# A change to a kernel

A Trainium2 kernel in raw Bass. Each change is traced through the code before it is run; then its result is given, and at the end why.

## The inputs

From the reference program:

~~~python
D_MODEL = 1024
BATCH = 1
SEQ = 512
DEPTH = 1
DN_HEADS = 4
DN_HEAD_DIM = 128
DN_WIDTH = DN_HEADS * DN_HEAD_DIM
DN_CONV = 5
DN_CHUNK = 64
N_DIR = 2
SWA_Q_HEADS = 8
SWA_KV_HEADS = 2
SWA_HEAD_DIM = 64
SWA_WIDTH = SWA_Q_HEADS * SWA_HEAD_DIM
SWA_KV_WIDTH = SWA_KV_HEADS * SWA_HEAD_DIM
WINDOW = 128
BLOCK = 128
ROPE_THETA = 10000.0
EPS = 1e-6
MIX_WIDTH = DN_WIDTH + SWA_WIDTH
SPLITS = (DN_WIDTH, DN_WIDTH, DN_WIDTH, DN_WIDTH, N_DIR * DN_HEADS, N_DIR * DN_HEADS,
          SWA_WIDTH, SWA_KV_WIDTH, SWA_KV_WIDTH, SWA_WIDTH)
IN_WIDTH = 4 * DN_WIDTH + 2 * N_DIR * DN_HEADS + 2 * SWA_WIDTH + 2 * SWA_KV_WIDTH
MIX_WIDTH_2 = D_MODEL
ATT_WIDTH = MIX_WIDTH_2 // 2
GMLP_WIDTH = MIX_WIDTH_2 - ATT_WIDTH
ATT_HEAD_DIM = 64
N_ATT_HEADS = ATT_WIDTH // ATT_HEAD_DIM
N_GMLP_GROUPS = 8
GMLP_GROUP_DIM = GMLP_WIDTH // N_GMLP_GROUPS
CHUNK = 128
Q_BLOCK = 128
D_FF = 2816
CONV_WIDTH = 3
Q_END = ATT_WIDTH
K_END = 2 * ATT_WIDTH
V_END = 3 * ATT_WIDTH
def setup_inputs(seed=0):
    out = dict(first_inputs(seed))
    for name, value in second_inputs(seed + 1).items():
        if name != "x":
            out[name + "_2"] = value
    return out
def setup_inputs(seed=0):
    import zlib
    import numpy as np
    out = dict(_drawn_inputs(seed))
    spreads = {}
    factors = {'norm_w': 3.627,
     'dn_out_norm_w': 5.81,
     'swa_q_norm_w': 8.0,
     'swa_k_norm_w': 8.0,
     'swa_sinks': 8.0,
     'norm_mix_g_2': 3.922,
     'gmlp_norm_g_2': 31.745,
     'norm_ffn_g_2': 13.064,
     'conv_b_2': 27.709,
     'norm_final_g_2': 21.596,
     'b_spatial_2': 4.2,
     'b_forget_2': 3.957}
    for name, (base, spread) in spreads.items():
        noise = np.random.default_rng([zlib.crc32(name.encode()), seed]).standard_normal(out[name].shape)
        drawn = base * np.exp(spread * noise) if base else spread * noise
        out[name] = __import__('jax').numpy.asarray(drawn.astype(out[name].dtype))
    for name, factor in factors.items():
        out[name] = (out[name] * factor).astype(out[name].dtype)
    return out
~~~

## The kernel

This version passes the check below. Parts that the changes do not touch are left out, as marked.

~~~python
import math
import numpy as np
import concourse.bass as bass
from concourse import mybir
F32 = mybir.dt.float32
F32R = mybir.dt.float32r
BF16 = mybir.dt.bfloat16
ALU = mybir.AluOpType
ACT = mybir.ActivationFunctionType
AX = mybir.AxisListType
KB = 1024
BASE = 16512
# ... lines 13 to 114 left out
class Mark:
# ... lines 116 to 118 left out
    def up(self, key):
        self.n += 1
        assert self.value.setdefault(key, self.n) == self.n, (self.sem.name, key)
        return self.sem
    def at(self, key):
        return self.sem, self.value.get(key, 1)
# ... lines 125 to 127 left out
    def wait_ge(self, sem, value):
        if self.seen.get(sem.name, 0) < value:
            self.seen[sem.name] = value
            self.e.wait_ge(sem, value)
class Ring:
    def __init__(self, emptied, held, at):
        self.emptied, self.held, self.at = emptied, held, at
    def over(self, ids):
        self.ids, self.i = list(ids), 0
    def take(self, key, by, hold=False):
        while self.ids[self.i % len(self.ids)] in self.held:
# ... lines 139 to 141 left out
        assert key not in self.at, key
        self.at[key] = (b, self.emptied[b])
# ... lines 144 to 148 left out
def program(nc, x, wflat, cfd, ppd, prd, wsd, tbd, seld, out):
    psum = [nc.alloc_psum_tensor(f"bank{i}", [128, 512], F32) for i in range(8)]
    def sb(name, shape, dt, kb):
        return nc.alloc_sbuf_tensor_at(name, shape, dt, offset=BASE + int(round(kb * KB)))
    NS = 4
    RAW = [sb(f"raw{i}", [128, 1024], F32, 4 * i) for i in range(NS)]
    WH = [sb(f"wh{i}", [128, 1024], F32R, 16 + 4 * i) for i in range(NS)]
    WL = [sb(f"wl{i}", [128, 1024], F32R, 32 + 4 * i) for i in range(NS)]
    C0 = 48
    CT = sb("consts", [128, NCF], F32, C0)
    PT_ = sb("pparams", [128, NPP], F32, C0 + 12)
    RT = sb("rparams", [128, NPR], F32, C0 + 13.125)
    GAIN = sb("gain", [128, 1024], F32, C0 + 16.25)
    NUb = sb("nub", [128, 128], BF16, C0 + 20.25)
    NLb = sb("nlb", [128, 128], BF16, C0 + 20.5)
    IDb = sb("idb", [128, 128], BF16, C0 + 20.75)
    CE = sb("ceps", [128, 2], F32, C0 + 22.5)
    small_at = [C0 + 22.625]
    def small(name, cols, shape=None):
        t = sb(name, shape or [128, cols], F32, small_at[0])
        small_at[0] += ((cols * 4 + 31) // 32 * 32) / KB
        assert small_at[0] <= C0 + 28
        return t
    Z0 = C0 + 28
    def zb(name, shape, dt, kb):
        n = 1
        for s in shape[1:]:
            n *= s
        assert kb + n * (2 if dt == BF16 else 4) / KB <= 131.8, name
        return sb(name, shape, dt, Z0 + kb)
    def cf(name, i=0):
        a, w = CF[name]
        return CT[:, a + 128 * i:a + 128 * (i + 1)] if name == "LM" else CT[:, a:a + w]
    def pp(name, i=0, n=1, parts=128):
        a, _ = PP[name]
        return PT_[0:parts, a + i:a + i + n]
    def pr(name):
        a, w = PR[name]
        return RT[:, a:a + w]
    eps = CE[:, 0:1]
    XH = zb("xh", [128, 8, 512], F32R, 0)
    XL = zb("xl", [128, 8, 512], F32R, 16)
    H = zb("h", [128, 4, 1024], F32, 32)
    XS1 = zb("xs1", [128, 4, 1024], F32, 88)
    QK = zb("qk", [128, 8, 512], F32, 48)
    VC = zb("vc", [128, 4, 512], F32, 64)
    KT = [zb(f"kt{c}", [128, 512], F32, (12, 14, 16, 18)[c]) for c in range(4)]
    VT = [zb(f"vt{c}", [128, 512], F32, (28, 30, 0, 2)[c]) for c in range(4)]
    SL8 = [zb(f"sl{j}", [128, 512], F32, 32 + 2 * j) for j in range(8)]
    MIX = zb("mix", [128, 4, 1024], F32, 88)
    SWR = zb("swr", [128, 4, 640], F32, 104)
    SV = zb("sv", [128, 4, 128], F32, 114)
# ... lines 201 to 207 stand in the diff
    LNQ = small("lnq", 1)
    g4 = lambda name: small(name, 32, [128, 2, 4, 4])
    BETA, NBETA, NGC, GG, SPA, SPB, GC, GL, EG, EGL, EL, BEG = (g4(n) for n in (
        "beta", "nbeta", "ngc", "gg", "spa", "spb", "gc", "gl", "eg", "egl", "el", "beg"))
    EA = small("ea", 8)
    NSINK = small("nsink", 8)
    SSQ = small("ssq", 40, [128, 4, 10])
    RO = small("ro", 16, [128, 4, 4])
    MX = small("mx", 32, [128, 4, 8])
    DEN = small("den", 32, [128, 4, 8])
    ES = small("es", 32, [128, 4, 8])
    LT = small("lt", 32, [128, 4, 8])
    VSS = small("vss", 32, [128, 4, 8])
    MX2 = small("mx2", 32, [128, 4, 8])
    DN2 = small("dn2", 32, [128, 4, 8])
    SF = small("sf", 12, [128, 4, 3])
    MP = [zb(f"mp{c}", [128, 2, 512], F32, (72, 4, 8, 76)[c]) for c in range(4)]
    AT = [zb(f"at{c}", [128, 2, 512], F32, (80, 20, 24, 84)[c]) for c in range(4)]
    def work(i, *at):
        at = dict(zip(("XF", "DD", "MR", "DT"), at))
        put = lambda n, m, dt: [at[m][0](f"{n.lower()}{i}{d}", [128, 512], dt, at[m][1][d]) for d in range(2)]
        W = {n: put(n, n, F32R) for n in at}
        W.update({n: put(n, m, F32) for n, m in (("EE", "XF"), ("MB", "DT"))})
        return W
# ... lines 232 to 242 stand in the diff
            dict(VB=zb("vb1", [128, 512], F32, 42), KB_=zb("kb1", [128, 512], F32, 44), KD=zb("kd1", [128, 512], F32, 46),
                 NW=zb("nw1", [128, 512], F32, 64), VN=zb("vn1", [128, 512], F32, 66), S=zb("s1", [128, 512], F32, 124))]
    WS = zb("ws", [128, 8, 128], F32, 104)
    TB = zb("tb", [128, 896], F32, 108)
    SELF = zb("self", [96, 1024], F32, 112)
    SEL = zb("sel", [96, 8, 128], BF16, 116)
    XS2 = zb("xs2", [128, 4, 1024], F32, 48)
    QK2 = zb("qk2", [128, 8, 512], F32, 48)
    V2 = zb("v2", [128, 4, 512], F32, 64)
    U2 = zb("u2", [128, 4, 512], F32, 72)
    VG = zb("vg", [128, 4, 512], F32, 80)
    MIX2 = zb("mix2", [128, 4, 1024], F32, 88)
    LF = zb("lf", [8, 512], F32, 118)
    LG = zb("lg", [8, 512], F32, 120)
    VSQ = [zb(f"vsq{i}", [128, 512], F32, 118 + 2 * i) for i in range(2)]
    C3 = zb("c3", [96, 512], BF16, 122)
    P2 = [zb(f"p2{i}", [128, 512], F32, 123 + 2 * i) for i in range(2)]
    P2T = [zb(f"p2t{i}", [128, 512], F32, 127 + 2 * i) for i in range(2)]
    XS3 = zb("xs3", [128, 4, 1024], F32, 92)
    AC = zb("ac", [128, 22, 512], F32, 48)
    TA = [zb(f"ta{i}", [128, 512], F32, 92 + 2 * i) for i in range(2)]
    TGG = [zb(f"tgg{i}", [128, 512], F32, 96 + 2 * i) for i in range(2)]
    AH = [zb(f"ah{i}", [128, 512], F32R, 108 + 2 * i) for i in range(4)]
    AL = [zb(f"al{i}", [128, 512], F32R, 116 + 2 * i) for i in range(4)]
    OUT = zb("outt", [128, 4, 1024], F32, 0)
    xv = x.rearrange("b (t p) d -> (b p) t d", p=128)
    ov = out.rearrange("b (t p) d -> (b p) t d", p=128)
    sem = lambda name: nc.alloc_semaphore(name)
    s_ident, s_const, s_params, s_gain = sem("s_ident"), sem("s_const"), sem("s_params"), sem("s_gain")
    s_x = [sem(f"s_x{i}") for i in range(4)]
    s_xagain, s_b2 = sem("s_xagain"), sem("s_b2")
    s_w = [sem(f"s_w{i}") for i in range(NS)]
    s_out = [sem("s_out0"), sem("s_out1")]
    marks = []
    def mark(name):
        marks.append(Mark(nc, name))
        return marks[-1]
    const_set = mark("const_set")
    w_hi, w_lo, dense = mark("w_hi"), mark("w_lo"), mark("dense")
    norm_a, norm_v = mark("norm_a"), mark("norm_v")
    turned, x_hi, x_lo = mark("turned"), mark("x_hi"), mark("x_lo")
    conv_a, conv_v, conv_s = mark("conv_a"), mark("conv_v"), mark("conv_s")
    qk_p, qk_a, qk_v, qk_g = mark("qk_p"), mark("qk_a"), mark("qk_v"), mark("qk_g")
    tok_p, tok_a = mark("tok_p"), mark("tok_a")
    gate_p, gate_a, gate_v = mark("gate_p"), mark("gate_a"), mark("gate_v")
    rope_p, rope_a, rope_v, rope_g = mark("rope_p"), mark("rope_a"), mark("rope_v"), mark("rope_g")
    proj = mark("proj")
    inv_p, inv_a, inv_v, inv_g = mark("inv_p"), mark("inv_a"), mark("inv_v"), mark("inv_g")
    scan_p, scan_a, scan_v, scan_g = mark("scan_p"), mark("scan_a"), mark("scan_v"), mark("scan_g")
    swa_p, swa_a, swa_v, swa_g = mark("swa_p"), mark("swa_a"), mark("swa_v"), mark("swa_g")
# ... lines 293 to 304 left out
    U_KV, U_Q, U_CH, U_SZ = 0, 4, 8, 20
    U_Z, U_OUT, U_V2, U_F, U_QK2, U_U2, U_OUT2, U_UP, U_DOWN = 24, 28, 36, 40, 41, 49, 57, 65, 109
# ... lines 307 to 317 left out
    BANK = {}
    emptied = [None] * 8
    held = set()
    G, BI = Ring(emptied, held, BANK), Ring(emptied, held, BANK)
# ... lines 322 to 324 left out
    def w_ahead(u):
        u = min(u, last_split[0], NU - 1)
        while issued[1] <= u:
            while issued[0] < min(issued[1] + NS, NU):
# ... lines 329 to 332 left out
        while issued[0] < min(issued[1] + NS, NU):
            do("load", issued[0])
            issued[0] += 1
    def split(which, tb, half):
        G.take((which, tb, half), (x_lo, (which, tb, half)))
        do("split", which, tb, half)
    def step(g, n=1):
        for _ in range(n):
            if next(g, "end") == "end":
                return False
        return True
    def in_turn(*gs):
        for g in gs:
            yield from g
    def tok(u0, which, ks, n, by):
        for tb in range(4):
            G.take(("tok", u0, tb), by(tb))
        for i in range(4):
            w_ahead(u0 + i + 2)
            do("tok", u0, i, which, ks, n)
            yield
    SLOT0, SLOTM = (0, 2, 4, 6), MIX_K
    G.over(range(8))
# ... lines 356 to 366 left out
    for u0, by in ((U_KV, lambda tb: (proj, ("v", tb))), (U_Q, lambda tb: (proj, ("q", tb)))):
        for tb in range(4):
            G.take(("tok", u0, tb), by(tb))
# ... lines 370 to 372 left out
    def qk_norm():
        for j in range(8):
            G.take(("qsum", j), (qk_a, ("ln", j)))
            do("qsum", j)
            yield
        for j in range(8):
            do("qexp", j)
            if j % 2:
                yield
    def to_tokens(what):
        for cb in range(4):
            G.take((what, cb), (tok_a, (what, cb)))
            do("to_tok", what, cb)
            yield
    def gates():
        do("gate1")
        yield
        G.take("gate", (gate_v, "gl"))
        do("gate2")
        yield
    def swa_prep():
        for tb in range(4):
            do("rope_sq", tb)
            yield
        do("rope_root")
        yield
        for tb in range(4):
            do("rope_scale", tb)
            yield
            do("rope", tb)
            yield
    def rope_turn():
        for i in range(5):
            G.take(("rope", i), (rope_a, i))
            do("rope_t", i)
            yield
    def invert(cb):
        take = lambda key, by, hold=False: BI.take(("inv", cb) + key, by, hold)
        for d in range(2):
            take(("gc", d), (inv_a, ("ee0", cb, d)))
            do("inv_decay", cb, d)
            yield
        take(("k",), (inv_v, ("m0", cb, 1)), True)
        take(("q",), (inv_v, ("a0", cb, 1)))
        do("inv_kq", cb)
        yield
        BI.let_go(("inv", cb, "k"))
        do("inv_m", cb)
        yield
        for d in range(2):
            take(("mt", d), (inv_v, ("dt", cb, 0, d)))
        do("inv_mt", cb)
        yield
        for lvl in range(1, 7):
            for d in range(2):
                take(("x", lvl, d), (inv_v, ("x", cb, lvl, d)))
            do("inv_x", cb, lvl)
            yield
            for d in range(2):
                take(("dt", lvl, d), (inv_a, ("dt", cb, lvl, d)))
            for d in range(2):
                take(("dd", lvl, d), (inv_a if d else inv_v, ("dd", cb, lvl, d)))
            do("inv_d", cb, lvl)
            yield
        for d in range(2):
            take(("x", 7, d), (inv_v, ("x", cb, 7, d)))
        do("inv_x7", cb)
        yield
        for d in range(2):
            take(("t", d), (inv_v, ("t", cb, d)))
        do("inv_t", cb)
        yield
    def swa():
        pieces = 32
        for n in range(pieces + 2):
            if n < pieces:
                do("swa_s", n)
                yield
            if 0 <= n - 1 < pieces:
                do("swa_t", n - 1)
                yield
            if 0 <= n - 2 < pieces:
                do("swa_o", n - 2)
                yield
    g2, g3 = gates(), swa_prep()
    for j in range(12):
        w_ahead(U_CH + j + 2)
        G.take(("ch", U_CH + j), (conv_v, (j, 4)))
        do("ch", U_CH + j, "n0", 1)
        if j:
            do("conv", j - 1)
            if 2 <= j <= 9:
                do("square", j - 2)
        step(g3)
        if j in (6, 8):
            step(g2)
    do("conv", 11)
    for g in (g2, g3):
        while step(g):
            pass
# ... lines 473 to 487 stand in the diff
        for tb in range(4):
            G.take(("tok", u0, tb), (proj, (name, tb)))
        G.ids, G.i = ids, i
        for k in range(4):
            w_ahead(u0 + k + 2)
            for tb in range(4):
# ... lines 494 to 532 stand in the diff
    emptied[5], emptied[6], emptied[7] = (swa_a, ("p", 31)), (swa_a, ("pt", 31)), (swa_v, ("o", 3))
    BI.over(range(8))
    G = BI
    def scan_keys(d, r):
        if r:
            BI.take(("nw", d, r), (scan_a, ("nw", d, r)))
        do("scan_keys", d, r)
    def scan_step(d, r):
        if r == 0:
            scan_keys(d, 0)
        BI.take(("vn", d, r), (scan_a, ("vn", d, r)))
        do("scan_v", d, r)
        yield
        if r:
            BI.take(("qs", d, r), (scan_v, ("o", d, r)))
        if r < 3:
            BI.take(("s", d, r), (scan_v, ("s", d, r)))
        BI.take(("av", d, r), (scan_a, ("o0", d, r)) if o_first(d, r) else (scan_v, ("o0", d, r)))
        do("scan_o", d, r)
        yield
        if r < 3:
            scan_keys(d, r + 1)
        yield
    o_first = lambda d, r: r < 2
    chunk = lambda d, r: r if d == 0 else 3 - r
    o_last = lambda cb: ("o", 1, 3 - cb) if cb < 2 else ("o", 0, cb)
    def dn_post(cb):
        do("dn_sq", cb)
        yield
        do("dn_mul", cb)
        yield
    def tok_out(u0, which, ks, n):
        for tb in range(4):
            G.take(("tok", u0, tb), (resid, (u0, tb)), True)
        for i in range(4):
            w_ahead(u0 + i + 2)
            do("tok", u0, i, which, ks, n)
            if i == 3:
                for tb in range(4):
                    G.let_go(("tok", u0, tb))
            yield
    gp = None
    for r in range(4):
        if r == 3:
            gp = in_turn(dn_post(1), dn_post(2))
            last_split[0] = NU
            w_ahead(30)
        ga, gb = scan_step(0, r), scan_step(1, r)
        live = True
        n = 0
        while live:
            la = step(ga)
# ... lines 585 to 588 left out
            lb = step(gb)
            live = la or lb
            if gp and n > 1:
                step(gp, 2)
        if r == 3:
# ... lines 594 to 596 left out
            step(ga)
            step(gb)
            step(go, 2)
            for g in (gp, ga, gb):
                while step(g):
                    pass
# ... lines 603 to 605 left out
    while step(go):
        pass
    def out_last(i, u0, src, which, ks):
        for tb in range(4):
            G.take(("tok", u0, tb), (resid, (u0, tb)), True)
# ... lines 611 to 613 left out
        for tb in range(4):
# ... lines 615 to 618 left out
            G.let_go(("tok", u0, tb))
# ... lines 620 to 632 left out
    for tb in range(4):
        G.take(("tok", U_V2, tb), (proj, ("v2", tb)), True)
    for i in range(4):
        w_ahead(U_V2 + i + 2)
        if i == 0:
            do("tok_a", U_V2, 0, "n1", SLOT0, 512)
# ... lines 639 to 644 left out
    for tb in range(4):
        G.let_go(("tok", U_V2, tb))
    w_ahead(U_F + 2)
    G.take(("ch", U_F), (fg_v, "lf0"))
    do("ch", U_F, "n1", 1)
    do("forget")
    for j in range(8):
        w_ahead(U_QK2 + j + 2)
        G.take(("ch", U_QK2 + j), (proj, ("qk2", j)))
        do("ch", U_QK2 + j, "n1", 1)
        if j == 1:
            G.take("cum_a", (fg_a, "lt"))
            do("cum_a")
        if j == 3:
            G.take("cum_b", (fg_v, "c"))
            do("cum_b")
        do("qk2", j)
    def gmlp():
        do("gm_w")
        for n in range(6):
            if n < 4:
                do("gm_sq", n)
            yield
# ... lines 668 to 670 left out
        yield
        do("gm_rec")
        yield
        do("gm_norm")
        yield
        for g in range(8):
            if g % 2 == 0:
                G.take(("gm", g), (gm_v, ("m", g + 1)))
# ... lines 679 to 681 left out
            yield
    def forget_attention():
        pieces = 32
        for n in range(pieces + 2):
            if n < pieces:
                do("fa_s", n)
                yield
            if 0 <= n - 1 < pieces:
                do("fa_t", n - 1)
                yield
            if 0 <= n - 2 < pieces:
                do("fa_o", n - 2)
                yield
# ... lines 695 to 698 left out
    for u0, name in ((U_U2, "u2"), (U_U2 + 4, "vg")):
        G.over((0, 1, 2, 3))
        for tb in range(4):
            G.take(("tok", u0, tb), (proj, (name, tb)))
        for i in range(4):
            w_ahead(u0 + i + 2)
            do("tok", u0, i, "n1", SLOT0, 512)
            step(ga, 7)
    G.over((0, 1, 2, 3))
    gg = gmlp()
    live = True
    while live:
        la = step(ga, 3)
        lb = step(gg)
        live = la or lb
    emptied[4], emptied[7], emptied[5], emptied[6] = (fa_a, ("p", 30)), (fa_a, ("p", 31)), (fa_a, ("pt", 31)), (fa_o, ("o", 3))
    G.over(range(8))
# ... lines 716 to 719 left out
    while step(go):
        pass
# ... lines 722 to 725 left out
    for u in (U_UP, U_UP + 1):
        G.take(("ch", u), up_by(u), True)
# ... lines 728 to 732 left out
    for u in (U_UP, U_UP + 1):
        G.let_go(("ch", u))
    for j in range(1, 22):
        for half in range(2):
            u = U_UP + 2 * j + half
            w_ahead(u + 2)
            G.take(("ch", u), up_by(u))
# ... lines 740 to 745 left out
    for i in range(8):
        G.take(("down", i), None)
# ... lines 748 to 773 left out
    def sync_engine(e):
        on = On(e)
# ... lines 776 to 796 left out
            e.dma_start(CT[:, 128:NCF], cfd[:, 128:NCF]).then_inc(s_const, 16)
            e.dma_start(RT[:], prd[0:NPR].partition_broadcast(128)).then_inc(s_params, 16)
        def x_again():
            for d in range(2):
                on.wait_ge(*scan_p.at(("av", d, 3)))
                on.wait_ge(*scan_v.at(("s", d, 2)))
            e.dma_start(H[:], xv).then_inc(s_xagain, 16)
        def b2_load():
            for cb in range(4):
                on.wait_ge(*inv_v.at(("t", cb, 1)))
            on.wait_ge(s_gain, 16)
            load_gain("norm_mix_g_2")
            for cb in range(4):
                on.wait_ge(*dn_v.at(("mix", cb)))
            on.wait_ge(*swa_g.at(3))
            e.dma_start(WS[:], wsd).then_inc(s_b2, 16)
            e.dma_start(TB[:], tbd).then_inc(s_b2, 16)
            e.dma_start(SELF[:], seld).then_inc(s_b2, 16)
        def gain(i):
            on.wait_ge(*norm_v.at(("xs", i - 1, 3)))
            on.wait_ge(s_gain, 16 * i)
            load_gain(("norm_ffn_g_2", "norm_final_g_2")[i - 2])
        def finish(tb):
            on.wait_ge(*fin_v.at(("out", tb, 1)))
            e.dma_start(ov[:, tb, 512:1024], OUT[:, tb, 512:1024]).then_inc(s_out[1], 16)
        def end():
            on.wait_ge(s_out[0], 64)
            on.wait_ge(s_out[1], 64)
        return dict(begin=begin, load=load, x_again=x_again, b2_load=b2_load, gain=gain, finish=finish, end=end)
    def pool_engine(e):
        on = On(e)
        def prep(u):
            n = widths[u]
            on.wait_ge(*w_hi.at(u))
            e.tensor_tensor(WL[u % NS][:, 0:n], RAW[u % NS][:, 0:n], WH[u % NS][:, 0:n].bitcast(F32), ALU.subtract).then_inc(w_lo.up(u), 1)
        def qexp(j):
            if j % 2 == 0:
                on.wait_ge(*qk_a.at(("exp", j)))
                e.tensor_tensor(QK[:, j, :], QK[:, j, :], SL8[j][:], ALU.mult).then_inc(qk_g.up(j), 1)
        def rope_sq(tb):
            rows = SWR[:].rearrange("p t (h d) -> p t h d", d=64)
            bc = lambda ap, n: ap.unsqueeze(1).broadcast_to([128, n, 64])
            on.wait_ge(*proj.at(("q", tb)))
            on.wait_ge(*proj.at(("k", tb)))
            if tb > 1:
                on.wait_ge(*rope_v.at(("ss", tb - 2)))
            e.tensor_tensor((R1, R2)[tb % 2][:], SWR[:, tb, :], SWR[:, tb, :], ALU.mult).then_inc(rope_g.up(("sq", tb)), 1)
            on.wait_ge(*rope_g.at(("sq", tb)))
            on.wait_ge(s_params, 32)
            e.tensor_tensor(rows[:, tb, 0:2], rows[:, tb, 0:2], bc(pr("swa_k_norm_w"), 2), ALU.mult).then_inc(rope_g.up(("k", tb)), 1)
            e.tensor_tensor(rows[:, tb, 2:10], rows[:, tb, 2:10], bc(pr("swa_q_norm_w"), 8), ALU.mult).then_inc(rope_g.up(("q", tb)), 1)
# ... lines 848 to 855 stand in the diff
            e.tensor_tensor(h3(mb), h3(mb), b4r(NBETA[:, d, cb, :]), ALU.mult).then_inc(inv_g.up(("mb", cb, d)), 1)
        def inv_turn_mask(cb):
            for d in range(2):
                at = h3(AT[cb][:, d, :])
                on.wait_ge(*inv_v.at(("a0", cb, d)))
                e.tensor_tensor(at, at, bc4(cf(("triU", "triL")[d])), ALU.mult).then_inc(inv_g.up(("a", cb, d)), 1)
        def inv_m(cb):
            for d in range(2):
                mp = h3(MP[cb][:, d, :])
                on.wait_ge(*inv_v.at(("m0", cb, d)))
                e.tensor_tensor(mp, mp, bc4(cf("ident")), ALU.add).then_inc(inv_g.up(("m", cb, d)), 1)
        def z_gain():
            on.wait_ge(s_params, 32)
            for cb in range(4):
                z = h3(MIX[:, cb, 0:512])
                on.wait_ge(*proj.at(("z", cb)))
                e.tensor_tensor(z, z, bc4(pr("dn_out_norm_w")), ALU.mult).then_inc(dn_g.up(cb), 1)
        def swa_o(n):
            qb, h = n // 8, n % 8
            if h == 7:
                on.wait_ge(*swa_v.at(("o", qb)))
                on.wait_ge(*proj.at(("sz", qb)))
                e.tensor_tensor(MIX[:, qb, 512:1024], MIX[:, qb, 512:1024], SWO[:], ALU.mult).then_inc(swa_g.up(qb), 1)
        def scan_keys(d, r):
            cb = chunk(d, r)
            W = SCAN[d]
            if r == 0:
                on.wait_ge(*inv_v.at(("t", 0, 1)))
                on.wait_ge(*inv_v.at(("t", 2, 1)))
                on.wait_ge(*swa_g.at(3))
            else:
                on.wait_ge(*scan_p.at(("av", d, r - 1)))
            on.wait_ge(*gate_v.at("beg"))
            on.wait_ge(*gate_a.at("egl"))
            on.wait_ge(*tok_a.at(("k", cb)))
            on.wait_ge(*tok_a.at(("v", cb)))
            k3 = h3(KT[cb][:])
            if r:
                e.tensor_tensor(h3(W["KB_"][:]), k3, b4r(BEG[:, d, cb, :]), ALU.mult).then_inc(scan_g.up(("kb", d, r)), 1)
            e.tensor_tensor(h3(W["VB"][:]), h3(VT[cb][:]), b4r(BETA[:, d, cb, :]), ALU.mult).then_inc(scan_g.up(("vb", d, r)), 1)
            if r < 3:
                e.tensor_tensor(h3(W["KD"][:]), k3, b4r(EGL[:, d, cb, :]), ALU.mult).then_inc(scan_g.up(("kd", d, r)), 1)
        def gm_w():
            on.wait_ge(s_b2, 48)
            for half in range(2):
                w4 = WS[:, 4 * half:4 * half + 4, :]
                e.tensor_tensor(w4, w4, bc4(cf("triU")), ALU.mult).then_inc(gm_g.up(("w", half)), 1)
        def gm_sq(n):
            on.wait_ge(*proj.at(("vg", n)))
            on.wait_ge(*fg_v.at("lo"))
# ... lines 906 to 915 left out
    def scalar_engine(e):
        on = On(e)
# ... lines 918 to 926 left out
        def prep(u):
# ... lines 928 to 931 left out
            if u == U_OUT:
                on.wait_ge(*inv_v.at(("t", 1, 1)))
                on.wait_ge(*inv_v.at(("t", 2, 1)))
# ... lines 935 to 944 left out
        def split(which, tb, half):
# ... lines 946 to 949 left out
                for d in range(2):
                    on.wait_ge(*scan_p.at(("av", d, 2 if half else 3)))
            elif which != "n0":
                on.wait_ge(*dense.at({"n1": (U_OUT + 7, tb), "m2": (U_U2 + 7, 3), "n2": (U_OUT2 + 7, tb)}[which]))
            act(xa, p4, ACT.Copy, x_hi.up((which, tb, half)))
        def conv(j):
            b, _ = BANK[("ch", U_CH + j)]
            dst = QK[:, j, :] if j < 8 else VC[:, j - 8, :]
            on.wait_ge(*dense.at((U_CH + j, 0)))
            on.wait_ge(s_params, 32)
            act(dst, psum[b][:, :], ACT.Copy, conv_a.up(j), scale=pp("dn_conv_w", j * 5 + 2))
            on.wait_ge(*conv_v.at((j, 4)))
            act(dst, dst, ACT.Silu, conv_s.up(j))
        def square(j):
            on.wait_ge(*conv_s.at(j))
            act(SL8[j][:], QK[:, j, :], ACT.Square, qk_a.up(("sq", j)))
        def qsum(j):
            b, _ = BANK[("qsum", j)]
            on.wait_ge(*qk_p.at(j))
            act(SL8[j][:], psum[b][:, :], ACT.Ln, qk_a.up(("ln", j)), bias=eps)
        def qexp(j):
            on.wait_ge(*qk_a.at(("ln", j)))
            on.wait_ge(*const_set.at("lnq"))
            act(SL8[j][:], SL8[j][:], ACT.Exp, qk_a.up(("exp", j)), scale=-0.5, bias=LNQ[:] if j < 4 else 0.0)
        def to_tok(what, cb):
            b, _ = BANK[(what, cb)]
            on.wait_ge(*tok_p.at((what, cb)))
            on.wait_ge(*dense.at((U_Z + 3, 3)))
            act((VT if what == "v" else KT)[cb][:], psum[b][:, :], ACT.Copy, tok_a.up((what, cb)))
        def gate1():
            dch = lambda ap: ap.rearrange("p c (d h) -> p d c h", d=2)
            bl = dch(BD[:, :, 0:8])
            on.wait_ge(s_params, 32)
            act(EA[:], pr("dn_a_log"), ACT.Exp, gate_a.up("ea"))
            on.wait_ge(*proj.at(("bd", 3)))
            for d in range(2):
                act(BETA[:, d], bl[:, d], ACT.Exp, gate_a.up(("beta", d)), scale=-1.0)
            on.wait_ge(*gate_v.at("abs"))
            act(SPB[:], SPB[:], ACT.Exp, gate_a.up("exp"), scale=-1.0)
            on.wait_ge(*gate_a.at("exp"))
            act(SPB[:], SPB[:], ACT.Ln, gate_a.up("ln"), bias=1.0)
        def gate2():
            on.wait_ge(*gate_v.at("gl"))
            act(EG[:], GC[:], ACT.Exp, gate_a.up("eg"))
            act(EL[:], GL[:], ACT.Exp, gate_a.up("el"))
            on.wait_ge(*gate_v.at("egl"))
            act(EGL[:], EGL[:], ACT.Exp, gate_a.up("egl"))
        def rope_root():
            on.wait_ge(*rope_v.at(("ss", 3)))
            act(SSQ[:], SSQ[:], ACT.Sqrt, rope_a.up("root"), bias=eps, scale=1.0 / 64)
# ... lines 1000 to 1007 stand in the diff
                evac(u0)
        def evac(u0):
            for tb in range(4):
                b, _ = BANK[("tok", u0, tb)]
                on.wait_ge(*dense.at((u0 + 3, tb)))
                p = psum[b]
                if u0 == U_KV:
                    act(BD[:, tb, :], p[:, 0:16], ACT.Copy, proj.up(("bd", tb)))
                    act(SWR[:, tb, 0:128], p[:, 16:144], ACT.Copy, proj.up(("k", tb)))
                    act(SV[:, tb, :], p[:, 144:272], ACT.Copy, proj.up(("v", tb)))
                else:
                    name, dst, f = {U_Q: ("q", SWR[:, tb, 128:640], ACT.Copy), U_SZ: ("sz", MIX[:, tb, 512:1024], ACT.Silu),
                                    U_Z: ("z", MIX[:, tb, 0:512], ACT.Silu), U_V2: ("v2", V2[:, tb, :], ACT.Copy),
                                    U_U2: ("u2", U2[:, tb, :], ACT.Gelu_apprx_tanh),
                                    U_U2 + 4: ("vg", VG[:, tb, :], ACT.Gelu_apprx_tanh)}[u0]
                    act(dst, p[:, :], f, proj.up((name, tb)))
        def inv_decay(cb, d):
            ee = WORK[cb]["EE"][d][:]
            b, _ = BANK[("inv", cb, "gc", d)]
            on.wait_ge(*inv_p.at(("gc", cb, d)))
            on.wait_ge(*gate_v.at("ngc"))
# ... lines 1029 to 1034 stand in the diff
                act(hs(ee, h), hs(psum[b], h), ACT.Abs, inv_a.up(("ee0", cb, d) if h == 3 else ("ee0", cb, d, h)),
                    bias=NGC[:, d, cb, h:h + 1])
            on.wait_ge(*inv_a.at(("ee0", cb, d)))
            act(ee, ee, ACT.Exp, inv_a.up(("ee", cb, d)), scale=-1.0)
        def inv_m(cb):
            for d in range(2):
                on.wait_ge(*inv_g.at(("m", cb, d)))
                act(WORK[cb]["MR"][d][:], MP[cb][:, d, :], ACT.Copy, inv_a.up(("mr", cb, d)))
        def inv_d(cb, lvl):
            W = WORK[cb]
            for d in range(2):
                b, _ = BANK[("inv", cb, "dt", lvl, d)]
                on.wait_ge(*inv_p.at(("dt", cb, lvl, d)))
                act(W["DT"][d][:], psum[b][:, :], ACT.Copy, inv_a.up(("dt", cb, lvl, d)))
            b, _ = BANK[("inv", cb, "dd", lvl, 1)]
            on.wait_ge(*inv_p.at(("dd", cb, lvl, 1)))
            act(W["DD"][1][:], psum[b][:, :], ACT.Copy, inv_a.up(("dd", cb, lvl, 1)))
        def swa_s(n):
            qb, h = n // 8, n % 8
            nk = swa_keys(qb)[1]
            on.wait_ge(*swa_v.at(("mx", n)))
# ... lines 1056 to 1062 stand in the diff
            if n % 2:
                nk = swa_keys(n // 8)[1]
                on.wait_ge(*swa_p.at(("t", n)))
                if n > 1:
                    on.wait_ge(*swa_p.at(("o", n - 2)))
                act(PMT[n % 2][:, 0:nk], psum[6][:, 0:nk], ACT.Copy, swa_a.up(("pt", n)))
        def swa_o(n):
            qb, h = n // 8, n % 8
            if h == 7:
                on.wait_ge(*swa_v.at(("es", qb)))
                act(ES[:, qb, :], ES[:, qb, :], ACT.Exp, swa_a.up(("es", qb)))
        def scan_keys(d, r):
            if r:
                b, _ = BANK[("nw", d, r)]
                on.wait_ge(*scan_p.at(("nw", d, r)))
                on.wait_ge(*scan_p.at(("av", d, r - 1)))
                act(SCAN[d]["NW"][:], psum[b][:, :], ACT.Copy, scan_a.up(("nw", d, r)), scale=-1.0)
        def scan_vn(d, r):
            b, _ = BANK[("vn", d, r)]
            on.wait_ge(*scan_p.at(("vn", d, r)))
            if r == 0:
                on.wait_ge(*inv_v.at(("t", 0, 1)))
                on.wait_ge(*swa_g.at(3))
            act(SCAN[d]["VN"][:], psum[b][:, :], ACT.Copy, scan_a.up(("vn", d, r)))
        def scan_o(d, r):
            if o_first(d, r):
                b, _ = BANK[("av", d, r)]
                on.wait_ge(*scan_p.at(("av", d, r)))
                act(O[:, chunk(d, r), :], psum[b][:, :], ACT.Copy, scan_a.up(("o0", d, r)))
        def dn_sq(cb):
            on.wait_ge(*scan_v.at(o_last(cb)))
            for h in range(4):
                act(OT[:, h * 128:(h + 1) * 128], O[:, cb, h * 128:(h + 1) * 128], ACT.Square, dn_a.up(("sq", cb, h)),
                    accum_out=RO[:, cb, h:h + 1])
            on.wait_ge(*dn_a.at(("sq", cb, 3)))
            act(RO[:, cb, :], RO[:, cb, :], ACT.Sqrt, dn_a.up(("rms", cb)), bias=eps, scale=1.0 / 128)
        def forget():
            on.wait_ge(*fg_v.at("abs"))
            act(LG[:], LG[:], ACT.Exp, fg_a.up("exp"), scale=-1.0)
            on.wait_ge(*fg_a.at("exp"))
            act(LG[:], LG[:], ACT.Ln, fg_a.up("ln"), bias=1.0)
        def cum_a():
            b, _ = BANK["cum_a"]
            on.wait_ge(*fg_p.at("lt"))
            act(LT[:].rearrange("p t h -> p (t h)"), psum[b][:, 0:32], ACT.Copy, fg_a.up("lt"))
        def qk2(j):
            b, _ = BANK[("ch", U_QK2 + j)]
            on.wait_ge(*dense.at((U_QK2 + j, 0)))
            act(QK2[:, j, :], psum[b][:, :], ACT.Copy, proj.up(("qk2", j)))
        def fa_s(n):
            qb, h = n // 8, n % 8
# ... lines 1114 to 1130 left out
        def up_post(j):
            for half, T_, c in ((0, TA, j), (1, TGG, 22 + j)):
# ... lines 1133 to 1137 left out
                elif j > 1:
# ... lines 1139 to 1164 left out
    def vector_engine(e):
        on = On(e)
# ... lines 1167 to 1247 left out
        def rope_sq(tb):
            on.wait_ge(*rope_g.at(("sq", tb)))
            e.tensor_reduce(SSQ[:, tb, :], (R1, R2)[tb % 2][:].rearrange("p (h d) -> p h d", d=64), AX.X, ALU.add).then_inc(
                rope_v.up(("ss", tb)), 1)
        def rope_root():
            on.wait_ge(*rope_a.at("root"))
            e.reciprocal(SSQ[:], SSQ[:]).then_inc(rope_v.up("r"), 1)
        def rope_scale(tb):
            on.wait_ge(*rope_v.at("r"))
            on.wait_ge(*rope_g.at(("q", tb)))
            tt(rows[:, tb], rows[:, tb], SSQ[:, tb, :].unsqueeze(2).broadcast_to([128, 10, 64]), ALU.mult, rope_v.up(("s", tb)))
        def rope(tb):
            cs, sn = (cf(n)[:, tb * 64:(tb + 1) * 64] for n in ("cos", "sin"))
            on.wait_ge(*rope_v.at(("s", tb)))
            on.wait_ge(s_const, 16)
            if tb:
                on.wait_ge(*rope_v.at(("qo", tb - 1)))
            tt(r1, rows[:, tb], cs.unsqueeze(1).broadcast_to([128, 10, 64]), ALU.mult, rope_v.up(("c", tb)))
            for o, i in ((0, 32), (32, 0)):
                tt(r2[:, :, o:o + 32], rows[:, tb, :, i:i + 32], sn[:, o:o + 32].unsqueeze(1).broadcast_to([128, 10, 32]), ALU.mult,
                   rope_v.up(("sn", tb, o)))
            on.wait_ge(*rope_v.at(("sn", tb, 32)))
            tt(rows[:, tb, 0:2], r1[:, 0:2], r2[:, 0:2], ALU.add, rope_v.up(("ko", tb)))
            qo = rows[:, tb, 2:10].rearrange("p (i g) d -> p g i d", g=2)
            tt(qo, r1[:, 2:10].rearrange("p (g i) d -> p g i d", g=2), r2[:, 2:10].rearrange("p (g i) d -> p g i d", g=2), ALU.add,
               rope_v.up(("qo", tb)))
        def inv_kq(cb):
            b, _ = BANK[("inv", cb, "q")]
            on.wait_ge(*inv_p.at(("q", cb)))
            if cb in (1, 2):
                on.wait_ge(*dense.at((U_Z + 3, 3)))
            for d in range(2):
                on.wait_ge(*inv_a.at(("ee", cb, d)))
                tt(AT[cb][:, d, :], psum[b][:, :], WORK[cb]["EE"][d][:], ALU.mult, inv_v.up(("a0", cb, d)))
        def inv_m(cb):
# ... lines 1283 to 1285 left out
            for d in range(2):
                on.wait_ge(*inv_g.at(("mb", cb, d)))
                tt(MP[cb][:, d, :], psum[b][:, :], W["MB"][d][:], ALU.mult, inv_v.up(("m0", cb, d)))
            for d in range(2):
                on.wait_ge(*inv_g.at(("m", cb, d)))
                tt(h3(W["DD"][d][:]), h3(MP[cb][:, d, :]), bc4(cf("LM", 7 * (1 - d))), ALU.mult, inv_v.up(("dd", cb, 0, d)))
        def inv_mt(cb):
            for d in range(2):
                b, _ = BANK[("inv", cb, "mt", d)]
                on.wait_ge(*inv_p.at(("mt", cb, d)))
                tt(h3(WORK[cb]["DT"][d][:]), h3(psum[b][:, :]), bc4(cf("LM", 7 * d)), ALU.mult, inv_v.up(("dt", cb, 0, d)))
        def inv_x(cb, lvl):
            for d in range(2):
                b, _ = BANK[("inv", cb, "x", lvl, d)]
                on.wait_ge(*inv_p.at(("x", cb, lvl, d)))
                tt(h3(WORK[cb]["XF"][d][:]), h3(psum[b][:, :]), bc4(cf("LM", 7 * d + lvl)), ALU.mult, inv_v.up(("x", cb, lvl, d)))
        def inv_d(cb, lvl):
            b, _ = BANK[("inv", cb, "dd", lvl, 0)]
            on.wait_ge(*inv_p.at(("dd", cb, lvl, 0)))
            e.tensor_copy(WORK[cb]["DD"][0][:], psum[b][:, :]).then_inc(inv_v.up(("dd", cb, lvl, 0)), 1)
        def inv_x7(cb):
            W = WORK[cb]
            for d in range(2):
                b, _ = BANK[("inv", cb, "x", 7, d)]
                on.wait_ge(*inv_p.at(("x", cb, 7, d)))
                stt(W["XF"][d][:], W["DT"][d][:].bitcast(F32), -2.0, psum[b][:, :], ALU.mult, ALU.add, inv_v.up(("x", cb, 7, d)))
        def inv_t(cb):
            W = WORK[cb]
            for d in range(2):
                b, _ = BANK[("inv", cb, "t", d)]
                on.wait_ge(*inv_p.at(("t", cb, d)))
                tt(MP[cb][:, d, :], W["DT"][d][:].bitcast(F32), psum[b][:, :], ALU.add, inv_v.up(("t", cb, d)))
# ... lines 1318 to 1325 left out
        def swa_t(n):
            if n % 2 == 0:
# ... lines 1328 to 1331 left out
                e.tensor_copy(PMT[n % 2][:, 0:nk], psum[6][:, 0:nk]).then_inc(swa_v.up(("pt", n)), 1)
        def swa_o(n):
            qb, h = n // 8, n % 8
            if h == 7:
# ... lines 1336 to 1346 left out
                tt(o8(SWO[:]), o8(psum[7][:, :]), DEN[:, qb, :].unsqueeze(2).broadcast_to([128, 8, 64]), ALU.mult, swa_v.up(("o", qb)))
# ... lines 1348 to 1513 left out
    def tensor_engine(e):
        on = On(e)
# ... lines 1516 to 1570 left out
        def tok_a(u0, i, which, ks, n):
# ... lines 1572 to 1598 left out
        def to_tok(what, cb):
# ... lines 1600 to 1607 left out
            t.then_inc(tok_p.up((what, cb)), 1)
# ... lines 1609 to 1615 left out
        def rope_t(i):
            p = bank(("rope", i))
            for tb in range(4):
                on.wait_ge(*rope_v.at(("qo", tb)))
                t = tr(hs(p, tb), SWR[:, tb, 0:128] if i == 4 else SWR[:, tb, 128 + i * 128:256 + i * 128])
            t.then_inc(rope_p.up(i), 1)
# ... lines 1622 to 1648 left out
        def inv_x(cb, lvl):
            W = WORK[cb]
            for d in range(2):
                p = bank(("inv", cb, "x", lvl, d))
                on.wait_ge(*inv_a.at(("mr", cb, d)))
                on.wait_ge(*(inv_a if lvl > 1 else inv_v).at(("dt", cb, lvl - 1, d)))
# ... lines 1655 to 1657 left out
        def inv_d(cb, lvl):
            W = WORK[cb]
            for d in range(2):
                p = bank(("inv", cb, "dt", lvl, d))
                on.wait_ge(*inv_v.at(("x", cb, lvl, d)))
                on.wait_ge(*(inv_a if d and lvl > 1 else inv_v).at(("dd", cb, lvl - 1, d)))
# ... lines 1664 to 1681 left out
        def inv_t(cb):
            W = WORK[cb]
            for d in range(2):
                p = bank(("inv", cb, "t", d))
                on.wait_ge(*inv_v.at(("x", cb, 7, d)))
                on.wait_ge(*(inv_a if d else inv_v).at(("dd", cb, 6, d)))
# ... lines 1688 to 1690 left out
        def swa_s(n):
# ... lines 1692 to 1698 left out
            else:
                p = bank(("swa", 5))
# ... lines 1701 to 1703 left out
            mm(p[:, 0:nk], SQT[psl, i, qb * 128:(qb + 1) * 128], SKT[psl, k0 * 128:k0 * 128 + nk], True, True)
# ... lines 1705 to 1707 left out
        def swa_t(n):
# ... lines 1709 to 1712 left out
            else:
                p = bank(("swa", 6))
            on.wait_ge(*swa_a.at(("p", n)))
            for k in range(nk // 128):
                t = tr(hs(p, k), hs(PM[n % 2], k))
            t.then_inc(swa_p.up(("t", n)), 1)
        def swa_o(n):
# ... lines 1720 to 1722 left out
            if n == 0:
                p = bank(("swa", 7))
                on.wait_ge(*proj.at(("v", 3)))
            elif h == 0:
# ... lines 1727 to 1729 left out
            for k in range(kn):
                t = mm(p[:, h * 64:(h + 1) * 64], hs(PMT[n % 2], k), SV[:, k0 + k, h // 4 * 64:h // 4 * 64 + 64], k == 0, k == kn - 1)
            t.then_inc(swa_p.up(("o", n)), 1)
        def scan_keys(d, r):
            if r:
# ... lines 1735 to 1737 left out
                on.wait_ge(*inv_v.at(("t", cb, d)))
# ... lines 1739 to 1741 left out
        def scan_vn(d, r):
# ... lines 1743 to 1745 left out
            on.wait_ge(*inv_v.at(("t", cb, d)))
# ... lines 1747 to 1817 left out
        def fa_o_(n):
# ... lines 1819 to 1823 left out
            elif h == 0:
# ... lines 1825 to 1853 left out
        return dict(split=split, ch=ch, tok=tok, tok_a=tok_a, tok_b=tok_b, last0=last0, last=last, pair=pair, qsum=qsum, to_tok=to_tok,
# ... lines 1855 to 1887 left out
        at, w = PP[name]
# ... lines 1889 to 1911 left out
~~~

## The check

Each version is built for the chip and then run in the instruction-level simulator with its race detector on. The run must end, and the outputs must be finite and agree with the reference within bounds. A version can fail by a data race, a semaphore race, a deadlock, NaN or inf, wrong values, a read of memory that it has not written, or a refusal by the build. The simulator fills memory that was never written with NaN and refuses most reads of bytes that still belong to an earlier tile.

## Change 1, to the kernel above

~~~diff
--- before.py
+++ after.py
@@ -201,7 +201,7 @@
     R1 = zb("r1", [128, 640], F32, 122)
     R2 = zb("r2", [128, 640], F32, 124.5)
     SKT = zb("skt", [128, 512], F32, 128)
-    SQT = zb("sqt", [128, 4, 512], F32, 64)
+    SQT = zb("sqt", [128, 4, 512], F32, 116)
     BD = small("bd", 64, [128, 4, 16])
     SS = [small(f"ss{i}", 4) for i in range(3)]
     RS = [small(f"rs{i}", 4) for i in range(3)]
@@ -232,11 +232,11 @@
     two_at = lambda f, o: (f, (o, o + 2))
     four_at = lambda f, o: [two_at(f, o + 4 * n) for n in range(4)]
     WORK = [work(0, *four_at(zb, 32)), work(1, *four_at(sb, 16)), work(2, *four_at(sb, 32)),
-            work(3, two_at(zb, 116), two_at(zb, 120), two_at(sb, C0 + 16.25), two_at(zb, 124))]
+            work(3, two_at(zb, 104), two_at(zb, 108), two_at(sb, C0 + 16.25), (zb, (112, 124)))]
     O = zb("o", [128, 4, 512], F32, 104)
-    PM = [zb(f"pm{i}", [128, 384], F32, 116 + 1.5 * i) for i in range(2)]
-    PMT = [zb(f"pmt{i}", [128, 384], F32, 119 + 1.5 * i) for i in range(2)]
-    SWO = zb("swo", [128, 512], F32, 122)
+    PM = [zb(f"pm{i}", [128, 384], F32, 64 + 1.5 * i) for i in range(2)]
+    PMT = [zb(f"pmt{i}", [128, 384], F32, 67 + 1.5 * i) for i in range(2)]
+    SWO = zb("swo", [128, 512], F32, 70)
     OT = zb("ot", [128, 512], F32, 116)
     SCAN = [dict(VB=zb("vb0", [128, 512], F32, 32), KB_=zb("kb0", [128, 512], F32, 34), KD=zb("kd0", [128, 512], F32, 36),
                  NW=zb("nw0", [128, 512], F32, 38), VN=zb("vn0", [128, 512], F32, 40), S=zb("s0", [128, 512], F32, 112)),
@@ -473,15 +473,7 @@
     G.over((4, 5, 6, 7))
     BI.over((4, 5, 6, 7))
     gi = [invert(cb) for cb in (0, 3, 1, 2)]
-    g1 = qk_norm()
-    def both(*gs):
-        live = True
-        while live:
-            live = False
-            for g in gs:
-                if step(g):
-                    live = True
-                    yield
+    g1 = in_turn(rope_turn(), qk_norm())
     def tok_parts(u0, name):
         ids, i = G.ids, G.i
         G.over((0, 1, 2, 3))
@@ -494,39 +486,33 @@
                 do("tok_b", u0, k, "n0", SLOT0, 512, tb)
                 yield
         do("evac", u0)
-    dense_parts = in_turn(tok_parts(U_SZ, "sz"), tok_parts(U_Z, "z"))
-    for n in range(6):
-        step(dense_parts)
-        step(g1, 2)
-        if n in (2, 4):
-            step(gi[1])
+    n = 0
+    for _ in in_turn(tok_parts(U_SZ, "sz"), tok_parts(U_Z, "z")):
+        n += 1
+        if n <= 16:
+            step(g1)
+        elif n % 2 == 0:
+            step(gi[n // 2 % 2])
     while step(g1):
         pass
-    g03 = both(gi[0], gi[1])
-    n = 0
-    while step(dense_parts):
-        n += 1
-        step(g03, 2 if n % 2 else 1)
-    gs = swa()
-    g1 = in_turn(to_tokens("v"), rope_turn(), to_tokens("k"))
+    BI.over((0, 1, 2, 3, 4, 5, 6, 7))
+    G.over((0, 1, 2, 3, 4))
+    g1 = in_turn(to_tokens("v"), to_tokens("k"))
+    for n in range(8):
+        step(g1)
+        step(gi[2 + n // 4])
+        step(gi[n % 2])
+    assert not step(g1)
     BI.over((0, 1, 2, 3, 4))
-    G.over((0, 1, 2, 3, 4))
-    step(gi[2], 2)
-    step(g1, 2)
-    step(gi[3], 2)
-    step(g1, 2)
-    while step(g03):
-        step(g1)
-    while step(g1):
-        pass
     for b in (5, 6, 7):
         BANK[("swa", b)] = (b, emptied[b])
+    gs = swa()
     live = True
     while live:
         live = False
-        for g in gi[2:]:
+        for g in gi:
             live = step(g) or live
-            step(gs, 3)
+            step(gs, 2)
     do("z_gain")
     while step(gs):
         pass
@@ -848,8 +834,6 @@
         def inv_decay(cb, d):
             W = WORK[cb]
             ee, mb = W["EE"][d][:], W["MB"][d][:]
-            if cb == 3:
-                on.wait_ge(*rope_v.at(("qo", 3)))
             on.wait_ge(*inv_a.at(("ee", cb, d)))
             e.tensor_tensor(h3(mb), h3(ee), bc4((cf("SL"), cf("SU"))[d]), ALU.mult).then_inc(inv_g.up(("mb0", cb, d)), 1)
             on.wait_ge(*inv_g.at(("mb0", cb, d)))
@@ -1000,8 +984,6 @@
         def rope_t(i):
             b, _ = BANK[("rope", i)]
             on.wait_ge(*rope_p.at(i))
-            on.wait_ge(*tok_a.at(("v", 3)))
-            on.wait_ge(*tok_p.at(("v", 3)))
             act(SKT[:] if i == 4 else SQT[:, i, :], psum[b][:, :], ACT.Copy, rope_a.up(i))
         def tok(u0, i, which, ks, n):
             if i == 3 and u0 not in (U_OUT, U_OUT2):
@@ -1029,6 +1011,8 @@
             if cb == 0:
                 on.wait_ge(*qk_g.at(6))
                 on.wait_ge(*qk_v.at(7))
+            if cb == 3:
+                on.wait_ge(*rope_p.at(4))
             if cb in (1, 2):
                 on.wait_ge(*dense.at((U_Z + 3, 3)))
             for h in range(4):
@@ -1056,7 +1040,7 @@
             if n > 1:
                 on.wait_ge(*swa_p.at(("t", n - 2)))
             else:
-                on.wait_ge(*inv_v.at(("t", 3, 1)))
+                on.wait_ge(*tok_p.at(("v", 3)))
             act(PM[n % 2][:, 0:nk], psum[5][:, 0:nk], ACT.Exp, swa_a.up(("p", n)), bias=MX[:, qb, h:h + 1], scale=0.125,
                 accum_out=DEN[:, qb, h:h + 1])
         def swa_t(n):
~~~

### Trace

1. The diff, hunk by hunk.
 - SQT moves from Z offset 64 to 116 KiB, so it covers 116–124.
 - WORK[3] moves: XF/EE to 104 and 106, DD to 108 and 110, DT/MB to 112 and 124. MR stays on GAIN's bytes.
 - PM moves to 64 and 65.5, PMT to 67 and 68.5, SWO to 70.
 - The schedule changes: `g1 = in_turn(rope_turn(), qk_norm())`; a new loop over the dense parts; an 8-trip loop with BI over 8 banks and G over 5; swa now starts after it and steps beside all four inversions.
 - Pool `inv_decay` loses the wait `rope_v.at(("qo", 3))` for cb 3.
 - Scalar `rope_t` loses its waits on `tok_a` and `tok_p` ("v", 3).
 - Scalar `inv_decay` gains `on.wait_ge(*rope_p.at(4))` for cb 3.
 - Scalar `swa_s` for n ≤ 1 waits on `tok_p` ("v", 3) instead of `inv_v` ("t", 3, 1).

2. SQT at 116–124 overlaps R1 (122–124.5). Can `rope_t` overwrite R1 while the vector engine still reads it? The tensor-engine `rope_t` waits `rope_v.at(("qo", tb))` for tb 0..3, and the qo add is the last reader of r1 for each tb. The scalar copy then waits `rope_p.at(i)`. The chain covers 122–124, and the old SQT waits guarded VC's bytes at 64, which SQT has left. This closes.

3. WORK[3] now lies on SWR (104–114) and on R1/R2 (124–126). EE[0] and EE[1] at 104–108 are written by the scalar engine, which first waits `rope_p.at(4)`. The transposes read every SWR tb, and the Trainium skill (TensorE page) states that matmuls complete in program order, so the fifth increment covers all five. Pool's MB write at 112 and 124 waits `inv_a` ("ee", 3, d), behind that same wait, and the rope transposes themselves waited for qo of tb 0..3. The removed Pool wait is therefore implied.

4. PM, PMT and SWO now occupy VC's 64–72. VC is read by the "v" transposes, and the first two PM writes wait `tok_p.at(("v", 3))`. PMT follows `swa_p` ("t", n), which follows `swa_a` ("p", n). SWO is written after that work too. Later tenants NW1 and VN1 (64–68): VN waits `swa_g.at(3)`, and NW comes after `scan_p` ("av", d, r-1). No overlap is left open among the printed lines.

5. O (104–112) and S0/S1 (112, 124) reuse WORK[3]. Is `inv_v` ("t", 3, 1) before them? Pool `scan_keys` waits `inv_v.at(("t", 2, 1))` at r = 0. The round robin ends cb 0 and cb 3 first, then cb 1 and cb 2, so that value lies above ("t", 3, 1) on the same counter. The exact consumer lines in `scan_vn` are partly left out; nothing printed opens a gap.

6. Now the schedule. How many yields does each generator give?
 - `tok_parts`: `for k in range(4)` by `for tb in range(4)`, one `yield` each: 16. Two of them give 32 trips, n = 1..32.
 - `rope_turn`: 5.
 - `qk_norm`: 8 for qsum, then `if j % 2: yield` over qexp j = 0..7: 4. Together 12.
 - `in_turn` adds none, so g1 has 17 yields.

7. First trips: n = 1..5 issue rope 0..4. n = 6..13 issue qsum 0..7. n = 14 issues qexp 0 and 1, n = 15 qexp 2 and 3, n = 16 qexp 4 and 5. The condition is `if n <= 16: step(g1)`, so qexp 6 and 7 are not issued there. At n = 17 neither branch runs, because 17 is odd. The rest of g1 is drained only by `while step(g1): pass`, which stands after the whole 32-trip loop.

8. Does an inversion that needs qexp 6 or 7 start before that drain? At n = 18, `gi[18 // 2 % 2]` is gi[1], cb 3. At n = 20, `gi[20 // 2 % 2]` is gi[0], cb 0. Its first piece is `do("inv_decay", 0, 0)`. The scalar code for it reads `if cb == 0: on.wait_ge(*qk_g.at(6))` and `on.wait_ge(*qk_v.at(7))`.

9. What produces `qk_g` key 6? Only Pool `qexp`: `if j % 2 == 0: on.wait_ge(*qk_a.at(("exp", j)))` followed by `.then_inc(qk_g.up(j), 1)`. Keys 0, 2, 4, 6 have values 1, 2, 3, 4. After qexp 0..5 the semaphore can reach 3 at most. The fourth increment needs `qk_a` ("exp", 6), which the scalar engine raises in its own `qexp(6)`: `act(SL8[j][:], SL8[j][:], ACT.Exp, qk_a.up(("exp", j)), ...)`.

10. Order on the scalar queue: `inv_decay(0, 0)` at n = 20, then `qexp(6)` only after n = 32. The Trainium skill (PSUM page) gives the ScalarE queue as strict FIFO, and a wait at its head blocks what stands behind it. So the scalar engine waits for `qk_g` >= 4, Pool waits for exp 6, and exp 6 sits behind the scalar engine's wait. That is a cycle.

11. Can something break the cycle? `Mark.at` falls back to 1 for an unrecorded key, which would weaken the wait only if no earlier pass recorded values; `setdefault` with its equality assertion fits repeated passes, and waits on work of engines built later need recorded values throughout. The body of `do` is left out; every printed use treats it as appending in call order. In the earlier version, 12 steps of `qk_norm` plus `while step(g1)` finished before gi[0] began, so the wait was always behind qexp 7. Here that order has been reversed.

12. Remaining places. Trip counts of the 8-trip loop: `to_tokens` twice is 8 yields, so `assert not step(g1)` holds. gi[0] and gi[1] get 4 + 4 steps and gi[2] and gi[3] get 4, of 19 yields each, so none ends early. WORK[1] and WORK[2] still wait on `dense` (U_Z+3, 3), issued earlier. The moved buffers end at 126 KiB, below 131.8.

13. Weighing: the memory moves are each closed by a printed wait. The loop split at 16, one short of g1's 17 steps, places `inv_decay(0, 0)` ahead of `qexp(6)` on one in-order queue, on every schedule. The forecast is a hang of the scalar engine at the `qk_g` wait, with Pool, vector and tensor engines stalling behind it.

Verdict before the run: it deadlocks (chance of passing: 4 in 100).

### Result

The version deadlocked.

~~~text
DeadlockException: Deadlock detected!
simulate(): machine quiescent with 17 timeline(s) still parked — deadlock:
  core 0 I-2136: parked on SemWait { wait: SyncWait { sync_type: semaphore, id: 142, ant_name: Some("inv_p"), wait_mode: sem_ge_imm, wait_value: Some(6), wait_reg: None }, receive_overhead_ns: 11 }
  core 0 I-311: parked on SemWait { wait: SyncWait { sync_type: semaphore, id: 118, ant_name: Some("w_lo"), wait_mode: sem_ge_imm, wait_value: Some(28), wait_reg: None }, receive_overhead_ns: 0 }
  core 0 I-3454: parked on SemWait { wait: SyncWait { sync_type: semaphore, id: 143, ant_name: Some("inv_a"), wait_mode: sem_ge_imm, wait_value: Some(10), wait_reg: None }, receive_overhead_ns: 35 }
[cut]
~~~

## Trying a fix

Steps 7 to 10 found it. `inv_a` >= 10 is the second `ee`, `("ee", 0, 0)`, which the stalled scalar `inv_decay(0, 0)` owes Pool; `w_lo` >= 28 is Pool's later prep of unit 27; `inv_p` >= 6 is likely downstream. The scalar line is cut.

~~~diff
--- before.py
+++ after.py
@@ -490,5 +490,5 @@
     for _ in in_turn(tok_parts(U_SZ, "sz"), tok_parts(U_Z, "z")):
         n += 1
-        if n <= 16:
+        if n <= 17:
             step(g1)
         elif n % 2 == 0:
~~~

Trip 17 now issues `qexp` 6 and 7, completing the 17 yields of `g1`. They precede `inv_decay(3, 0)` at trip 18 and `inv_decay(0, 0)` at trip 20 on every queue, so `qk_g` can reach 4. No bank is taken at that trip and no inversion step moves. The remaining risk is a hidden race in the moved buffers, or a later stall, in left-out `scan` or `swa` lines; the printed waits and trip counts make that the smaller chance. Chance of passing: 85 in 100.

The patched version passed the check.

The run confirms the cure: `g1` finishes at trip 17, ahead of both inversions, and the change gives up nothing. `while step(g1)` now drains nothing. One forecast clause is false: "No bank is taken at that trip". `qexp` takes none, but `tok_parts(U_Z, "z")` runs its four `G.take` calls there. That `inv_p` lies downstream was a guess at left-out lines. The buffer moves were not tested alone, nor the patched version on a chip.

## Why change 1 failed

The rule comes from the code plus the Trainium skill's PSUM page: ScalarE's queue is strict FIFO, so a wait at its head must not need an instruction queued behind it. Before the change, `step(g1, 2)` over six trips and then `while step(g1)` finished `qk_norm` before gi[0] began. A chip would hang as well (not run), since the blocked order lies in the instruction stream.

The trace in hindsight. The forecast of a deadlock was right; steps 6 to 10 decided it. On recount, one clause of step 10 is false: Pool is not waiting for exp 6. Its own `inv_decay(0, 0)` is queued before its `qexp(6)` and holds it at `inv_a` ("ee", 0, 0), which the blocked scalar engine never raises; the cycle stands all the same. Step 11 rested on the left-out body of `do`, taken as appending in call order; the results agree with that. The buffer moves closed in steps 2 to 5 are carried unchanged by the patched version, so its pass supports them in the simulator; step 5 leaned partly on left-out `scan_vn` lines, so the clause of step 13 that the memory moves "are each closed by a printed wait" claims more than the trace had shown. No second fault showed.

To carry over. When a change interleaves instruction generators, count their yields against the steps granted, and check that no queued wait on an in-order engine needs an instruction the same engine gets only later.
